# A change to a kernel

A Trainium2 kernel in Tile. Each change is traced through the code before it is run; then its result is given, and at the end why.

## The reference

~~~python
import jax, jax.numpy as jnp
from jax import lax
import numpy as np
D_MODEL = 1024
BATCH = 1
SEQ = 1024
DEPTH = 1
N_META = 16
ATTN_HEADS = 8
HEAD_DIM = D_MODEL // 16
D_ATTN = ATTN_HEADS * HEAD_DIM
CONV_GROUPS = 8
D_CONV = D_MODEL // 2
CONV_WIDTH = 3
D_MIX = D_ATTN + D_CONV
Q_BLOCK = 128
EPS = 1e-6
SPLIT_SIZES = (D_ATTN, D_ATTN, D_ATTN, ATTN_HEADS, D_ATTN, D_CONV, D_CONV, D_CONV, D_CONV)
D_IN = sum(SPLIT_SIZES)
SPLIT_POINTS = tuple(int(s) for s in np.cumsum(SPLIT_SIZES)[:-1])
kernel_name = "hymba_fox_shortconv_hybrid"
def _rmsnorm(x, g):
    xf = x.astype(jnp.float32)
    y = xf * lax.rsqrt(jnp.mean(xf * xf, axis=-1, keepdims=True) + EPS)
    return (y * g.astype(jnp.float32)).astype(x.dtype)
def _group_rmsnorm(y, g, n_groups):
    lead = y.shape[:-1]
    c = y.shape[-1]
    yf = y.astype(jnp.float32).reshape(lead + (n_groups, c // n_groups))
    yf = yf * lax.rsqrt(jnp.mean(yf * yf, axis=-1, keepdims=True) + EPS)
    return (yf.reshape(lead + (c,)) * g.astype(jnp.float32)).astype(y.dtype)
def _fox_attention(q, k, v, cum_logf):
    b, l, h, dh = q.shape
    scale = dh ** -0.5
    key_pos = jnp.arange(l)
    c_keys = jnp.transpose(cum_logf, (0, 2, 1))
    def block(args):
        q_blk, c_blk, t_blk = args
        s = jnp.einsum('bqhd,bkhd->bhqk', q_blk, k,
                       preferred_element_type=jnp.float32) * scale
        s = s + jnp.transpose(c_blk, (0, 2, 1))[..., :, None] - c_keys[:, :, None, :]
        s = jnp.where(key_pos[None, :] <= t_blk[:, None], s, -jnp.inf)
        p = jax.nn.softmax(s, axis=-1)
        return jnp.einsum('bhqk,bkhd->bqhd', p.astype(v.dtype), v)
    out_meta = block((q[:, :N_META], cum_logf[:, :N_META], key_pos[:N_META]))
    n_blk = (l - N_META) // Q_BLOCK
    q_r = jnp.transpose(q[:, N_META:].reshape(b, n_blk, Q_BLOCK, h, dh), (1, 0, 2, 3, 4))
    c_r = jnp.transpose(cum_logf[:, N_META:].reshape(b, n_blk, Q_BLOCK, h), (1, 0, 2, 3))
    t_r = key_pos[N_META:].reshape(n_blk, Q_BLOCK)
    out_r = lax.map(block, (q_r, c_r, t_r))
    out_r = jnp.transpose(out_r, (1, 0, 2, 3, 4)).reshape(b, l - N_META, h, dh)
    return jnp.concatenate([out_meta, out_r], axis=1)
def _causal_depthwise_conv(x, w):
    c = x.shape[-1]
    return lax.conv_general_dilated(
        x, w.reshape(CONV_WIDTH, 1, c).astype(x.dtype),
        window_strides=(1,), padding=[(CONV_WIDTH - 1, 0)],
        dimension_numbers=('NWC', 'WIO', 'NWC'), feature_group_count=c)
def _hybrid_layer(h, norm_g, w_in, b_f, conv_w, attn_norm_g, conv_norm_g, w_out):
    b, l, _ = h.shape
    u = _rmsnorm(h, norm_g)
    proj = jnp.einsum('bld,de->ble', u, w_in)
    q, k, v, f_logit, z_attn, gate_b, gate_c, xc, z_conv = jnp.split(proj, SPLIT_POINTS, axis=-1)
    log_f = jax.nn.log_sigmoid(f_logit.astype(jnp.float32) + b_f.astype(jnp.float32))
    cum_logf = jnp.cumsum(log_f, axis=1)
    shp = (b, l, ATTN_HEADS, HEAD_DIM)
    attn = _fox_attention(q.reshape(shp), k.reshape(shp), v.reshape(shp), cum_logf)
    y_attn = _group_rmsnorm(attn.reshape(b, l, D_ATTN), attn_norm_g, ATTN_HEADS) * jax.nn.silu(z_attn)
    conv = _causal_depthwise_conv(gate_c * xc, conv_w)
    y_conv = _group_rmsnorm(gate_b * conv, conv_norm_g, CONV_GROUPS) * jax.nn.silu(z_conv)
    mix = jnp.concatenate([y_attn, y_conv], axis=-1)
    return h + jnp.einsum('ble,ed->bld', mix, w_out)
def setup_inputs(seed: int = 0) -> dict:
    key = jax.random.key(seed)
    ks = jax.random.split(key, 10)
    f32 = jnp.float32
    x = jax.random.normal(ks[0], (BATCH, SEQ, D_MODEL), f32)
    meta = jax.random.normal(ks[1], (N_META, D_MODEL), f32)
    norm_g = 1.0 + 0.02 * jax.random.normal(ks[2], (DEPTH, D_MODEL), f32)
    w_in = jax.random.normal(ks[3], (DEPTH, D_MODEL, D_IN), f32) * D_MODEL ** -0.5
    b_f = jax.random.uniform(ks[4], (DEPTH, ATTN_HEADS), f32, minval=1.0, maxval=5.0)
    conv_w = jax.random.normal(ks[5], (DEPTH, CONV_WIDTH, D_CONV), f32) * CONV_WIDTH ** -0.5
    attn_norm_g = 1.0 + 0.02 * jax.random.normal(ks[6], (DEPTH, D_ATTN), f32)
    conv_norm_g = 1.0 + 0.02 * jax.random.normal(ks[7], (DEPTH, D_CONV), f32)
    w_out = jax.random.normal(ks[8], (DEPTH, D_MIX, D_MODEL), f32) * D_MIX ** -0.5
    final_norm_g = 1.0 + 0.02 * jax.random.normal(ks[9], (D_MODEL,), f32)
    return {"x": x, "meta": meta, "norm_g": norm_g, "w_in": w_in, "b_f": b_f,
            "conv_w": conv_w, "attn_norm_g": attn_norm_g, "conv_norm_g": conv_norm_g,
            "w_out": w_out, "final_norm_g": final_norm_g}
def reference(x, meta, norm_g, w_in, b_f, conv_w, attn_norm_g, conv_norm_g, w_out, final_norm_g):
    b = x.shape[0]
    meta_b = jnp.broadcast_to(meta.astype(x.dtype)[None], (b, N_META, x.shape[-1]))
    h = jnp.concatenate([meta_b, x], axis=1)
    for layer in range(DEPTH):
        h = _hybrid_layer(h, norm_g[layer], w_in[layer], b_f[layer], conv_w[layer],
                          attn_norm_g[layer], conv_norm_g[layer], w_out[layer])
    return _rmsnorm(h[:, N_META:], final_norm_g)
_drawn_inputs = setup_inputs
def setup_inputs(seed=0):
    import zlib
    import numpy as np
    out = dict(_drawn_inputs(seed))
    spreads = {}
    factors = {'norm_g': 2.755, 'attn_norm_g': 7.539, 'conv_norm_g': 8.0, 'final_norm_g': 2.846}
    for name, (base, spread) in spreads.items():
        noise = np.random.default_rng([zlib.crc32(name.encode()), seed]).standard_normal(out[name].shape)
        drawn = base * np.exp(spread * noise) if base else spread * noise
        out[name] = __import__('jax').numpy.asarray(drawn.astype(out[name].dtype))
    for name, factor in factors.items():
        out[name] = (out[name] * factor).astype(out[name].dtype)
    return out
~~~

## The kernel

This version passes the check below.

~~~python
from contextlib import ExitStack
import concourse.bass as bass
import concourse.tile as tile
from concourse import mybir
from concourse.masks import make_identity
from concourse._compat import with_exitstack
F32 = mybir.dt.float32
BF16 = mybir.dt.bfloat16
F32R = mybir.dt.float32r
AF = mybir.ActivationFunctionType
ALU = mybir.AluOpType
AX = mybir.AxisListType
PSUM = bass.MemoryType.PSUM
DRAM = bass.MemoryType.DRAM
P = 128
L = 1040
NM = 16
S = 1024
D = 1024
KT = 8
HEADS = 8
DH = 64
EPS = 1e-6
NEG = -1.0e30
KCH = ((0, 348), (348, 346), (694, 346))
CCH = ((14, 342), (356, 342), (698, 342))
QCH = ((NM, 512), (NM + 512, 512))
SCH = tuple(tuple((a, b - a) for a, b in zip(e, e[1:])) for e in (
    (0, 144), (0, 272), (0, 400), (0, 264, 528), (0, 328, 656), (0, 392, 784), (0, 456, 912), (0, 346, 692, 1040)))
@with_exitstack
def hybrid_kernel(ctx, tc, hT, h, w_q, w_vf, w_m, w_o, gn, bf, cw, ga, gc, gf, out):
    nc = tc.nc
    R_SIDE = "right"
    TABLES = "natural_log_exp_and_others"
    def f(ap):
        return ap.bitcast(F32)
    def tables():
        tc.keep_in_program_order(nc.scalar.preload_act_table_set(TABLES))
    const = ctx.enter_context(tc.tile_pool(name="const", bufs=1))
    dram = ctx.enter_context(tc.tile_pool(name="dram", bufs=1, space=DRAM))
    tables()
    qd = [dram.tile([2, P, S], F32, name=f"qd{i}") for i in range(4)]
    kd = [dram.tile([2, P, L], F32, name=f"kd{i}") for i in range(4)]
    vd = dram.tile([HEADS, P, 9 * P], F32, name="vd")
    cd = dram.tile([2, HEADS, 9 * P], F32, name="cd")
    yd = [dram.tile([P, S], F32, name=f"yd{i}") for i in range(8)]
    ident = const.tile([P, P], F32, name="ident")
    make_identity(nc, ident)
    ones = const.tile([P, P], F32, name="ones")
    nc.gpsimd.memset(ones, 1.0)
    tri = const.tile([P, P], F32, name="tri")
    nc.gpsimd.affine_select(out=tri, in_=ones, pattern=[[1, P]], compare_op=ALU.is_ge,
                            fill=0.0, base=0, channel_multiplier=-1)
    blk32 = const.tile([P, P], F32, name="blk32")
    nc.gpsimd.memset(blk32, 0.0)
    nc.gpsimd.memset(blk32[0:DH, 0:DH], 1.0 / DH)
    nc.gpsimd.memset(blk32[DH:P, DH:P], 1.0 / DH)
    blk = const.tile([P, P], F32R, name="blk")
    nc.vector.tensor_copy(blk, blk32)
    maskn = const.tile([P, 144], F32, name="maskn")
    nc.gpsimd.memset(maskn, 0.0)
    nc.gpsimd.affine_select(out=maskn, in_=maskn, pattern=[[-1, 144]], compare_op=ALU.is_ge,
                            fill=NEG, base=NM, channel_multiplier=1)
    epst = const.tile([P, 1], F32, name="epst")
    nc.vector.memset(epst, EPS)
    gnt = const.tile([P, KT], F32, name="gnt")
    bft = const.tile([P, HEADS], F32, name="bft")
    cwt = const.tile([P, 4, 3], F32, name="cwt")
    gat = const.tile([P, 4], F32, name="gat")
    gct = const.tile([P, 4], F32, name="gct")
    rtok = const.tile([P, 9], F32, name="rtok")
    rbc = const.tile([P, L], F32, name="rbc")
    r2bc = const.tile([P, L], F32, name="r2bc")
    def rsqrt_small(pool, v, r, tag):
        n = v.shape[-1]
        t = pool.tile([P, n], F32, name=f"{tag}t")
        nc.scalar.activation(t, v, AF.Ln, scale=2.0 ** -40)
        nc.scalar.activation(t, t, AF.Exp, scale=-0.5)
        u = pool.tile([P, n], F32, name=f"{tag}u")
        w = pool.tile([P, n], F32, name=f"{tag}w")
        nc.vector.tensor_scalar_mul(w, v, -0.5 * 2.0 ** -60)
        nc.vector.tensor_mul(u, t, w)
        nc.vector.tensor_mul(u, u, t)
        nc.vector.scalar_tensor_tensor(r, u, 1.5 * 2.0 ** -20, t, ALU.add, ALU.mult)
    def behind(ins):
        tc.keep_in_program_order(ins)
    PIN = True
    def pinned(ins):
        if PIN:
            tc.keep_in_program_order(ins)
    def hi_pool(hi, src):
        nc.gpsimd.tensor_scalar(hi, src, 1.0, 1.0, ALU.mult, ALU.mult)
    def lo_vec(lo, src, hi):
        nc.vector.tensor_tensor(lo, src, f(hi), ALU.subtract)
    xctx = ExitStack()
    xpool = xctx.enter_context(tc.tile_pool(name="xpool", bufs=1, side=R_SIDE))
    wp = xctx.enter_context(tc.tile_pool(name="wp", bufs=2, side=R_SIDE))
    xhi, xlo = [], []
    for k in range(KT):
        xhi.append(xpool.tile([P, L], F32R, name=f"xhi{k}"))
        xlo.append(xpool.tile([P, L], F32R, name=f"xlo{k}"))
    order = [0, 1, 2, 3]
    for i in range(4):
        order += [4 + 4 * i, 5 + 4 * i, 7 + 4 * i] + ([20 + i, 6 + 4 * i] if i < 3 else [6 + 4 * i, 20 + i])
    staged, ready = {}, {}
    def load_w(m):
        staged[m] = wp.tile([P, KT, P], F32, name="wm", bufs=1)
        ins = nc.sync.dma_start(staged[m], w_m[m].rearrange("p (k c) -> p k c", k=KT))
        if m < 4:
            behind(ins)
    def split_w(m):
        ws = staged.pop(m)
        whi = wp.tile([P, KT, P], F32R, name="wmhi")
        wlo = wp.tile([P, KT, P], F32R, name="wmlo")
        hi_pool(whi, ws)
        lo_vec(wlo, ws, whi)
        ready[m] = whi, wlo
    def block_steps(m, chunks, psum, done):
        at = order.index(m)
        nxt = order[at + 1] if at + 1 < len(order) else None
        steps = []
        total = KT * len(chunks)
        for c, (t0, w) in enumerate(chunks):
            box = {}
            for k in range(KT):
                def step(c=c, t0=t0, w=w, k=k, box=box):
                    i = c * KT + k
                    if i == 0 and nxt is not None:
                        load_w(nxt)
                    if i == int(0.4 * total) and nxt is not None:
                        split_w(nxt)
                    if k == 0:
                        box["ps"] = psum()
                    ps = box["ps"]
                    whi, wlo = ready[m]
                    for n, (wt, xt) in enumerate(((whi, xhi[k]), (whi, xlo[k]), (wlo, xhi[k]))):
                        ins = nc.tensor.matmul(ps[:, :w], wt[:, k, :], xt[:, t0:t0 + w],
                                               start=(k == 0 and n == 0), stop=(k == KT - 1 and n == 2))
                        if m >= 4:
                            pinned(ins)
                    if k == KT - 1:
                        done(c, ps)
                steps.append((3 * w / 2400.0, step))
        return steps
    def run(steps):
        for _, s in steps:
            s()
    with ExitStack() as ca:
        ps1 = ca.enter_context(tc.tile_pool(name="ps1", bufs=7, space=PSUM))
        psx = ca.enter_context(tc.tile_pool(name="psx", bufs=1, space=PSUM))
        psum1 = lambda: ps1.tile([P, 512], F32, name="ps")
        kp = ca.enter_context(tc.tile_pool(name="kp", bufs=2))
        qk = ca.enter_context(tc.tile_pool(name="qk", bufs=1))
        st = ca.enter_context(tc.tile_pool(name="st", bufs=2))
        sm = ca.enter_context(tc.tile_pool(name="sm", bufs=1))
        zero = sm.tile([P, 512], BF16, name="zero")
        nc.vector.memset(zero, 0.0)
        pw = psx.tile([P, 512], F32, name="px")
        for i in range(11):
            nc.tensor.matmul(pw, zero[:, :P], zero, start=True, stop=True)
        psq = [[(psx if (m, c) == (3, 1) else ps1).tile([P, 512], F32, name="px" if (m, c) == (3, 1) else "ps")
                for c in range(2)] for m in range(4)]
        with ExitStack() as c1:
            wq = c1.enter_context(tc.tile_pool(name="wq", bufs=3))
            for k in range(KT):
                ws = wq.tile([P, 512], F32, name="ws")
                behind(nc.sync.dma_start(ws, w_q[k * P:(k + 1) * P, :]))
                if k == 0:
                    behind(nc.sync.dma_start(gnt, gn))
                xs = wq.tile([P, L], F32, name="xs")
                whi = wq.tile([P, 512], F32R, name="wqhi")
                wlo = wq.tile([P, 512], F32R, name="wqlo")
                nc.scalar.copy(whi, ws)
                for a, b in ((0, 528), (528, L)) if k == 0 else ((0, L),):
                    behind(nc.sync.dma_start(xs[:, a:b], hT[:, k, a:b]))
                    nc.scalar.activation(xhi[k][:, a:b], xs[:, a:b], AF.Copy, scale=gnt[:, k:k + 1])
                    nc.vector.scalar_tensor_tensor(xlo[k][:, a:b], xs[:, a:b], gnt[:, k:k + 1], f(xhi[k][:, a:b]),
                                                   ALU.mult, ALU.subtract)
                lo_vec(wlo, ws, whi)
                for m in range(4):
                    ms = slice(m * P, (m + 1) * P)
                    for n, (wt, xt) in enumerate(((whi, xhi[k]), (whi, xlo[k]), (wlo, xhi[k]))):
                        for c in range(2):
                            nc.tensor.matmul(psq[m][c], wt[:, ms], xt[:, NM + 512 * c:NM + 512 * c + 512],
                                             start=(k == 0 and n == 0), stop=(k == KT - 1 and n == 2))
            load_w(0)
            split_w(0)
            for t, v in ((bft, bf.broadcast_to([P, HEADS])), (cwt, cw), (gat, ga), (gct, gc)):
                behind(nc.sync.dma_start(t, v))
            qraw = [[qk.tile([P, 512], F32, name=f"qraw{m}{c}") for c in range(2)] for m in range(4)]
            for m in range(4):
                nc.scalar.copy(qraw[m][0], psq[m][0])
                nc.vector.tensor_copy(qraw[m][1], psq[m][1])
            ss = sm.tile([P, 9], F32, name="ss")
            nc.vector.memset(ss, 1.0)
            for j in range(9):
                n = P if j < 8 else NM
                ht = st.tile([P, D], F32, name="ht")
                behind(nc.sync.dma_start(ht[:n], h[j * P:j * P + n, :]))
                nc.scalar.activation(ht[:n], ht[:n], AF.Square, accum_out=ss[:n, j:j + 1])
        nc.vector.tensor_scalar(ss, ss, 1.0 / D, EPS, ALU.mult, ALU.add)
        rsqrt_small(sm, ss, rtok, "x")
        for b in range(3):
            pr = psx.tile([P, 512], F32, name="px")
            w = 512 if b < 2 else NM
            for i in range(4 if b < 2 else 1):
                j = 4 * b + i
                n = P if j < 8 else NM
                nc.tensor.transpose(pr[:, i * P:i * P + n], rtok[:n, j:j + 1].broadcast_to([n, P]), ident[:n, :n])
            nc.vector.tensor_copy(rbc[:, 512 * b:512 * b + w], pr[:, :w])
        nc.scalar.activation(r2bc, rbc, AF.Square)
        wv = ca.enter_context(tc.tile_pool(name="wv", bufs=1))
        vhi = [wv.tile([P, 520], F32R, name=f"wvhi{k}") for k in range(KT)]
        vlo = [wv.tile([P, 520], F32R, name=f"wvlo{k}") for k in range(KT)]
        def k_done(m):
            kf = kp.tile([P, L], F32, name="kf")
            kh = kp.tile([P, L], F32R, name="kh")
            kl = kp.tile([P, L], F32R, name="kl")
            def done(c, ps):
                t0, w = KCH[c]
                cs = slice(t0, t0 + w)
                nc.vector.tensor_mul(kf[:, cs], ps[:, :w], rbc[:, cs])
                nc.scalar.copy(kh[:, cs], kf[:, cs])
                lo_vec(kl[:, cs], kf[:, cs], kh[:, cs])
                if c == 2:
                    nc.sync.dma_start(kd[m][0], f(kh))
                    nc.sync.dma_start(kd[m][1], f(kl))
            return done
        k0 = block_steps(0, KCH, psum1, k_done(0))
        run(k0[:1])
        for k in range(KT):
            ws = st.tile([P, 520], F32, name="wvs")
            behind(nc.sync.dma_start(ws, w_vf[k * P:(k + 1) * P, :]))
            nc.scalar.copy(vhi[k], ws)
            lo_vec(vlo[k], ws, vhi[k])
        run(k0[1:])
        run(block_steps(1, KCH, psum1, k_done(1)))
        for m in range(4):
            for c in range(2):
                qf = qraw[m][c]
                nc.vector.scalar_tensor_tensor(qf, qf, DH ** -0.5, rbc[:, NM + 512 * c:NM + 512 * c + 512],
                                               ALU.mult, ALU.mult)
                qh = st.tile([P, 512], F32R, name="qh")
                ql = st.tile([P, 512], F32R, name="ql")
                nc.scalar.copy(qh, qf)
                lo_vec(ql, qf, qh)
                nc.sync.dma_start(qd[m][0, :, 512 * c:512 * c + 512], f(qh))
                nc.sync.dma_start(qd[m][1, :, 512 * c:512 * c + 512], f(ql))
        fl = wv.tile([P, 9, HEADS], F32, name="fl")
        nc.gpsimd.memset(fl, 0.0)
        for j in range(9):
            n = P if j < 8 else NM
            ts_ = slice(j * P, j * P + n)
            ps = [psum1() for _ in range(2)]
            for k in range(KT):
                for i, (xt, wt) in enumerate(((xhi[k], vhi[k]), (xhi[k], vlo[k]), (xlo[k], vhi[k]))):
                    for c in range(2):
                        nc.tensor.matmul(ps[c][:n, :260], xt[:, ts_], wt[:, 260 * c:260 * c + 260],
                                         start=(k == 0 and i == 0), stop=(k == KT - 1 and i == 2))
            rj = rtok[:n, j:j + 1]
            vt = st.tile([P, HEADS, DH], F32, name="vt")
            if n < P:
                nc.gpsimd.memset(vt, 0.0)
            vflat = vt.rearrange("p h d -> p (h d)")
            nc.scalar.activation(vflat[:n, 0:260], ps[0][:n, :260], AF.Copy, scale=rj)
            nc.scalar.activation(vflat[:n, 260:512], ps[1][:n, :252], AF.Copy, scale=rj)
            nc.vector.scalar_tensor_tensor(fl[:n, j, :], ps[1][:n, 252:260], rj, bft[:n], ALU.mult, ALU.add)
            vv = st.tile([P, HEADS, 2, DH], F32R, name="vv")
            hi_pool(vv[:, :, 0, :], vt)
            lo_vec(vv[:, :, 1, :], vt, vv[:, :, 0, :])
            nc.sync.dma_start(vd[:, :, j * P:(j + 1) * P].rearrange("h p x -> p h x"),
                              f(vv).rearrange("p h a d -> p h (a d)"))
        lf = wv.tile([P, 9, HEADS], F32, name="lf")
        ab = wv.tile([P, 9, HEADS], F32, name="ab")
        acc = wv.tile([P, 9, HEADS], F32, name="acc")
        nc.scalar.activation(ab, fl, AF.Abs)
        nc.scalar.activation(ab, ab, AF.Exp, scale=-1.0)
        nc.scalar.activation(ab, ab, AF.Ln, bias=1.0)
        nc.vector.scalar_tensor_tensor(lf, fl, 0.0, ab, ALU.min, ALU.subtract)
        nc.vector.memset(acc[:, 0, :], 0.0)
        for j in range(1, 9):
            nc.vector.tensor_add(acc[:, j, :], acc[:, j - 1, :], lf[:, j - 1, :])
        run(block_steps(2, KCH, psum1, k_done(2)))
        pc = psx.tile([P, 512], F32, name="px")
        pcv = pc[:, :72].rearrange("p (h j) -> p h j", h=HEADS)
        nc.tensor.matmul(pcv, tri, lf.rearrange("p j h -> p h j"), start=True, stop=False)
        nc.tensor.matmul(pcv, ones, acc.rearrange("p j h -> p h j"), start=False, stop=True)
        cn = wv.tile([P, 72], F32, name="cn")
        nc.vector.tensor_scalar_mul(cn, pc[:, :72], -1.0)
        half = block_steps(3, KCH, psum1, k_done(3))
        run(half[:8])
        pt = psx.tile([P, 512], F32, name="px")
        nc.tensor.transpose(pt[:72, :P], cn, ident)
        ct = wv.tile([72, P], F32, name="ct")
        nc.vector.tensor_copy(ct, pt[:72, :P])
        ch = wv.tile([72, P], F32R, name="ch")
        cl = wv.tile([72, P], F32R, name="cl")
        nc.scalar.copy(ch, ct)
        lo_vec(cl, ct, ch)
        nc.sync.dma_start(cd[0].rearrange("h (j p) -> (h j) p", p=P), f(ch))
        nc.sync.dma_start(cd[1].rearrange("h (j p) -> (h j) p", p=P), f(cl))
        run(half[8:])
    own = ctx.enter_context(tc.tile_pool(name="own", bufs=1, reuse_waits="tile"))
    cp = ExitStack()
    pj = ctx.enter_context(tc.tile_pool(name="pj", bufs=2, space=PSUM, reuse_waits="tile"))
    psm = ctx.enter_context(tc.tile_pool(name="psm", bufs=1, space=PSUM, reuse_waits="tile"))
    psn = ctx.enter_context(tc.tile_pool(name="psn", bufs=2, space=PSUM, reuse_waits="tile"))
    pst = cp.enter_context(tc.tile_pool(name="pst", bufs=2, space=PSUM, reuse_waits="tile"))
    pso = cp.enter_context(tc.tile_pool(name="pso", bufs=1, space=PSUM, reuse_waits="tile"))
    stk = ctx.enter_context(tc.tile_pool(name="stk", bufs=2, reuse_waits="tile"))
    pnp = cp.enter_context(tc.tile_pool(name="pnp", bufs=1, reuse_waits="tile"))
    pp = cp.enter_context(tc.tile_pool(name="pp", bufs=2, reuse_waits="tile"))
    cv_ = xctx.enter_context(tc.tile_pool(name="cv", bufs=1, side=R_SIDE, reuse_waits="tile"))
    psumj = lambda: pj.tile([P, 512], F32, name="pj")
    NORM_LAG = 7.0
    norms, open_norm = [], []
    def norm(y, g, z, res):
        sq = own.tile([P, 512], F32, name="gsq")
        nc.scalar.activation(sq, y, AF.Square)
        sh = own.tile([P, 512], F32R, name="gsh")
        sl = own.tile([P, 512], F32R, name="gsl")
        nc.scalar.copy(sh, sq)
        lo_vec(sl, sq, sh)
        def rest():
            pm = psm.tile([P, 512], F32, name="pm")
            pinned(nc.tensor.matmul(pm, blk, sh, start=True, stop=False))
            pinned(nc.tensor.matmul(pm, blk, sl, start=False, stop=True))
            nc.scalar.activation(sq, pm, AF.Ln, bias=epst[:, 0:1])
            nc.scalar.activation(sq, sq, AF.Exp, scale=-0.5)
            nc.vector.tensor_mul(sq, sq, y)
            nc.vector.scalar_tensor_tensor(res, sq, g, z, ALU.mult, ALU.mult)
        return rest
    def tick(x):
        if open_norm:
            open_norm[1] -= x
            if open_norm[1] <= 0.0:
                open_norm[0]()
                open_norm.clear()
        elif norms:
            open_norm.extend((norms.pop(0)(), NORM_LAG))
    def flush():
        while norms or open_norm:
            tick(1e3)
    def silu(z):
        a = own.tile([P, 512], F32, name="otmp")
        nc.scalar.activation(a, z, AF.Abs)
        nc.scalar.activation(a, a, AF.Exp, scale=-1.0)
        nc.scalar.activation(a, a, AF.Ln, bias=1.0)
        nc.vector.scalar_tensor_tensor(a, z, 0.0, a, ALU.min, ALU.subtract)
        nc.scalar.activation(a, a, AF.Exp)
        nc.vector.tensor_mul(z, z, a)
    zsil, heads, outs, gated, soon = {}, {}, {}, set(), []
    filler = []
    late = []
    for i in range(4):
        box = {}
        def c_done(c, ps, box=box):
            if c == 0:
                box["cx"] = cv_.tile([P, 1026], F32, name="cx")
            t0, w = CCH[c]
            nc.vector.tensor_mul(box["cx"][:, t0 - 14:t0 - 14 + w], ps[:, :w], r2bc[:, t0:t0 + w])
        def x_done(c, ps, box=box, i=i):
            cx = box["cx"]
            t0, w = CCH[c]
            sl = slice(t0 - 14, t0 - 14 + w)
            nc.vector.tensor_mul(cx[:, sl], ps[:, :w], cx[:, sl])
            if c == 2:
                cv = box["cv"] = cv_.tile([P, S], F32, name="cv")
                nc.gpsimd.tensor_scalar(cv, cx[:, 2:1026], cwt[:, i, 2:3], 1.0, ALU.mult, ALU.mult)
                nc.vector.scalar_tensor_tensor(cv, cx[:, 1:1025], cwt[:, i, 1:2], cv, ALU.mult, ALU.add)
                nc.vector.scalar_tensor_tensor(cv, cx[:, 0:1024], cwt[:, i, 0:1], cv, ALU.mult, ALU.add)
                nc.vector.tensor_mul(cv, cv, rbc[:, NM:L])
        def b_done(c, ps, box=box):
            cs = slice(512 * c, 512 * c + 512)
            nc.vector.tensor_mul(box["cv"][:, cs], ps, box["cv"][:, cs])
        def zc_done(c, ps, box=box):
            if c == 0:
                box["zc"] = cv_.tile([P, S], F32, name="zc")
            nc.vector.tensor_mul(box["zc"][:, 512 * c:512 * c + 512], ps, rbc[:, NM + 512 * c:NM + 512 * c + 512])
            silu(box["zc"][:, 512 * c:512 * c + 512])
        def z_done(c, ps, box=box, i=i):
            if c == 0:
                zsil[i] = own.tile([P, S], F32, name="zs", bufs=2)
            nc.vector.tensor_mul(zsil[i][:, 512 * c:512 * c + 512], ps, rbc[:, NM + 512 * c:NM + 512 * c + 512])
            silu(zsil[i][:, 512 * c:512 * c + 512])
            if c == 1:
                gated.add(len(gated))
                finish_soon()
        def fin(c, box=box, i=i):
            cs = slice(512 * c, 512 * c + 512)
            def go():
                y = own.tile([P, 512], F32, name="gy", bufs=2)
                rest = norm(box["cv"][:, cs], gct[:, i:i + 1], box["zc"][:, cs], y)
                def end():
                    rest()
                    nc.sync.dma_start(yd[4 + i][:, cs], y)
                return end
            norms.insert(0, go)
        mine = block_steps(4 + 4 * i, CCH, psumj, c_done)
        for at, s in late:
            mine[at:at] = [(0.0, s)]
        gate = block_steps(20 + i, QCH, psumj, z_done)
        last = block_steps(6 + 4 * i, QCH, psumj, b_done)
        mine += block_steps(5 + 4 * i, CCH, psumj, x_done) + block_steps(7 + 4 * i, QCH, psumj, zc_done)
        if i < 3:
            mine += gate + last
        else:
            for todo, at, c in ((last, 11, 0), (gate, 2, 1)):
                todo.insert(at, (0.0, lambda fin=fin, c=c: fin(c)))
            mine += last + gate
        filler += mine
        late = [(9, lambda fin=fin: fin(1)), (3, lambda fin=fin: fin(0))]
    ORDER = (4, 5, 6, 0, 1, 2, 7, 3)
    whi, wlo, mhi, mlo = {}, {}, {}, {}
    queue, ahead = {}, []
    rooms = ["q1", "k1", "q2", "k2"] * 7
    def room():
        name = rooms.pop(0)
        return f(stk.tile([P, S if name[0] == "q" else L], F32R, name=name)[:, 0:S])
    def room_v():
        return stk.tile([P, 9, P], F32R, name="v2")[:, 0:8, :].rearrange("p j x -> p (j x)")
    def fetch(e):
        queue[e] = room(), room()
        nc.sync.dma_start(queue[e][0], w_o[e * P:(e + 1) * P, :])
        nc.sync.dma_start(queue[e][1], yd[e])
    def out_tiles(pool, e, *parts):
        for d, name in parts:
            d[e] = pool.tile([P, D], F32R, name=f"{name}{e}")
    def load_out(e):
        w, y = queue.pop(e)
        nc.scalar.copy(whi[e], w)
        nc.gpsimd.tensor_tensor(wlo[e], w, f(whi[e]), ALU.subtract)
        nc.scalar.copy(mhi[e], y)
        lo_vec(mlo[e], y, mhi[e])
        for _ in range(2):
            if ahead:
                ahead.pop(0)()
    S_AT = ((0.0, 0.7), (0.0, 0.5), (0.0, 0.8))
    T_AT = 0.04
    V_LAG = 2
    WAIT = 1.0
    LEFT = 8.0
    FAST = 2.0
    HEAD = 6.0
    pn = [pnp.tile([P, (j + 2) * P if j % 4 < 3 else (j + 1) * P + NM], F32, name=f"pn{j}") for j in range(8)]
    nmx, smx = [], []
    for c in range(2):
        nmx.append(pnp.tile([P, 4, 3], F32, name=f"nmx{c}"))
        smx.append(pnp.tile([P, 4, 3], F32, name=f"smx{c}"))
        nc.gpsimd.memset(nmx[c], -NEG)
        nc.gpsimd.memset(smx[c], 0.0)
    def load_head(hd):
        m, e = divmod(hd, 2)
        es = slice(DH * e, DH * e + DH)
        q1 = stk.tile([P, S], F32R, name="q1")
        q2 = stk.tile([P, S], F32R, name="q2")
        k1 = stk.tile([P, L], F32R, name="k1")
        k2 = stk.tile([P, L], F32R, name="k2")
        v2 = stk.tile([P, 9, P], F32R, name="v2")
        nc.gpsimd.memset(f(q2[DH:DH + 2, :]), 1.0)
        nc.sync.dma_start(f(q1[0:DH]), qd[m][0, es, :])
        nc.sync.dma_start(f(k1[0:DH]), kd[m][0, es, :])
        nc.sync.dma_start(f(q1[DH:P]), qd[m][1, es, :])
        nc.sync.dma_start(f(k1[DH:P]), kd[m][0, es, :])
        nc.sync.dma_start(f(q2[0:DH]), qd[m][0, es, :])
        nc.sync.dma_start(f(k2[0:DH]), kd[m][1, es, :])
        nc.sync.dma_start(f(k2[DH:DH + 2, :]), cd[:, hd, 0:L])
        nc.sync.dma_start(f(v2).rearrange("p j x -> p (j x)"), vd[hd])
        heads[hd] = q1, q2, k1, k2, v2
    load_head(0)
    def s_step(hd, j, i):
        q1, q2, k1, k2, _ = heads[hd]
        c = j // 4
        k0, w = SCH[j][i]
        last = i == len(SCH[j]) - 1
        qs, ks = slice(j * P, j * P + P), slice(k0, k0 + w)
        ps = psn.tile([P, 512], F32, name="pn")
        pinned(nc.tensor.matmul(ps[:, :w], q1[:, qs], k1[:, ks], start=True, stop=False))
        pinned(nc.tensor.matmul(ps[:, :w], q2[:DH + 2, qs], k2[:DH + 2, ks], start=False, stop=True))
        if last:
            nc.vector.tensor_add(ps[:, w - 144:w], ps[:, w - 144:w], maskn)
        at = (slice(None), j % 4, slice(i, i + 1))
        nc.vector.tensor_reduce(nmx[c][at], ps[:, :w], AX.X, ALU.max, negate=True)
        nc.scalar.activation(pn[j][:, ks], ps[:, :w], AF.Exp, bias=nmx[c][at], accum_out=smx[c][at])
    def s_end(c):
        mx = pnp.tile([P, 4], F32, name="mx")
        nc.vector.tensor_reduce(mx, nmx[c], AX.X, ALU.min)
        e = pnp.tile([P, 4, 3], F32, name="e")
        nc.gpsimd.tensor_tensor(e, mx.unsqueeze(2).broadcast_to([P, 4, 3]), nmx[c], ALU.subtract)
        nc.scalar.activation(e, e, AF.Exp)
        t = pnp.tile([P, 4, 3], F32, name="t")
        nc.gpsimd.tensor_mul(t, e, smx[c])
        s = pnp.tile([P, 4], F32, name="s")
        nc.gpsimd.tensor_add(s, t[:, :, 0], t[:, :, 1])
        nc.gpsimd.tensor_add(s, s, t[:, :, 2])
        nc.vector.reciprocal(s, s)
        fc = pnp.tile([P, 4, 3], F32, name="fc", bufs=2)
        nc.gpsimd.tensor_mul(fc, e, s.unsqueeze(2).broadcast_to([P, 4, 3]))
        for i in range(3):
            for j in range(4 * c, 4 * c + 4):
                if i < len(SCH[j]):
                    k0, w = SCH[j][i]
                    nc.gpsimd.tensor_scalar(pn[j][:, k0:k0 + w], pn[j][:, k0:k0 + w], fc[:, j % 4, i:i + 1], 1.0,
                                            ALU.mult, ALU.mult)
    def t_step(c, kt, box):
        kn = NM if kt == 4 * c + 4 else P
        ks = slice(kt * P, kt * P + kn)
        pt = pst.tile([P, 512], F32, name="pt")
        at = 512
        for j in range(4 * c + 3, max(4 * c, kt) - 1, -1):
            at = (j - 4 * c) * P
            pinned(nc.tensor.transpose(pt[:kn, at:at + P], pn[j][:, ks], ident))
        if kt > 4 * c:
            at -= 32
            pinned(nc.tensor.transpose(pt[:kn, at:at + 32], pn[kt - 1][96:P, ks], ident[96:P, 96:P]))
        ph = pp.tile([P, 512], F32R, name="ph")
        pl = pp.tile([P, 512], F32R, name="pl")
        nc.scalar.copy(ph[:kn, at:], pt[:kn, at:])
        lo_vec(pl[:kn, at:], pt[:kn, at:], ph[:kn, at:])
        box[kt] = kn, at, ph, pl
    def v_step(hd, c, kt, box):
        kn, at, ph, pl = box.pop(kt)
        v2 = heads[hd][4]
        if kt == 0:
            box["po"] = pso.tile([P, 512], F32, name="po")
        po = box["po"]
        for i, t in enumerate((ph, pl)):
            pinned(nc.tensor.matmul(po[:, at:], v2[:kn, kt, :], t[:kn, at:],
                                    start=(kt == 0 and i == 0), stop=(kt == 4 * c + 4 and i == 1)))
    def fold(hd, c, box):
        m, e = divmod(hd, 2)
        if (m, "o") not in outs:
            outs[m, "o"] = own.tile([P, S], F32, name="o", bufs=2)
        o = outs[m, "o"]
        po = box["po"]
        a, b = (slice(0, DH), slice(DH, P)) if e == 0 else (slice(DH, P), slice(0, DH))
        tmp = own.tile([P, 512], F32, name="otmp")
        nc.scalar.copy(tmp[a], po[b])
        nc.vector.tensor_tensor(o[a, 512 * c:512 * c + 512], po[a], tmp[a], ALU.add)
    def attn_finish(m, c):
        cs = slice(512 * c, 512 * c + 512)
        def go():
            y = own.tile([P, 512], F32, name="gy", bufs=2)
            rest = norm(outs[m, "o"][:, cs], gat[:, m:m + 1], zsil[m][:, cs], y)
            def end():
                rest()
                nc.sync.dma_start(yd[m][:, cs], y)
            return end
        norms.append(go)
    def finish_soon(m=None, c=None):
        if m is not None:
            soon.append((m, c))
        while soon and soon[0][0] in gated:
            attn_finish(*soon.pop(0))
    for j in range(8):
        if j % 4 < 3:
            nc.gpsimd.memset(pn[j][:, (j + 1) * P + NM:], 0.0)
    def spread(steps, todo, lo, hi):
        whole = sum(x for x, _ in todo) or 1.0
        at = 0.0
        for x, s in todo:
            steps.append((lo + (hi - lo) * (at + x / 2) / whole, x, s))
            at += x
    stages = []
    for g in range(-1, 2 * HEADS):
        steps = []
        if g >= 0 and g % 2 == 0 and g // 2 + 1 < HEADS:
            steps.append((0.0, 0.0, lambda hd=g // 2 + 1: load_head(hd)))
        if g + 1 < 2 * HEADS:
            hd, c = (g + 1) // 2, g % 2
            todo = [(2 * SCH[j][i][1] / 2400.0 + 0.06, lambda hd=hd, j=j, i=i: s_step(hd, j, i))
                    for j in range(4 * c, 4 * c + 4) for i in range(len(SCH[j]))]
            lo, hi = S_AT[g % 2 if g >= 0 else 2]
            spread(steps, todo, lo, hi)
            steps.append((hi, 0.0 if g >= 0 else WAIT, lambda c=c: s_end(c)))
        if g >= 0:
            hd, c = g // 2, 1 - g % 2
            box = {}
            tv = []
            nk = 4 * c + 5
            for kt in range(nk + V_LAG):
                if kt < nk:
                    w = 512 - max(0, (kt - 4 * c) * P - 32)
                    tv.append((w / 1200.0, lambda c=c, kt=kt, box=box: t_step(c, kt, box)))
                if kt >= V_LAG:
                    w = 512 - max(0, (kt - V_LAG - 4 * c) * P - 32)
                    tv.append((w / 1200.0, lambda hd=hd, c=c, kt=kt - V_LAG, box=box: v_step(hd, c, kt, box)))
            spread(steps, tv, T_AT, 0.985)
            steps.append((0.99, 0.0, lambda hd=hd, c=c, box=box: fold(hd, c, box)))
            if g > 0 and (g - 1) % 4 >= 2:
                steps.append((0.05, 0.43, lambda m=(g - 1) // 4, c=g % 2: finish_soon(m, c)))
        stages.append([(x, s) for _, x, s in sorted(steps, key=lambda t: t[0])])
    def weave(main, units, head, left):
        rest = sum(x for x, _ in main)
        more = sum(x for x, _ in units) - left
        owed = head
        for x, s in [(0.0, lambda: None)] + main:
            owed += x * more / max(rest, 0.1)
            rest -= x
            s()
            tick(x)
            while units and owed > 0.0:
                y, u = units.pop(0)
                u()
                tick(y)
                more -= y
                owed -= y
    stages[-1].insert(0, (0.0, lambda: [fetch(e) for e in ORDER[:3]]))
    weave([t for st_ in stages for t in st_], filler, HEAD, LEFT)
    finish_soon(3, 0)
    cp.close()
    mixa = ctx.enter_context(tc.tile_pool(name="mixa", bufs=1, reuse_waits="tile"))
    st = ctx.enter_context(tc.tile_pool(name="st6", bufs=3, reuse_waits="tile"))
    ps6 = ctx.enter_context(tc.tile_pool(name="ps6", bufs=3, space=PSUM, reuse_waits="tile"))
    cells = [(t, c, 512) for t in range(7) for c in (0, 512)] + [(7, 0, 512), (7, 512, 256), (7, 768, 256)]
    AHEAD = 7
    hhs, s2s, held = {}, {}, {}
    def residual(t):
        if t not in hhs:
            hhs[t] = room()
            nc.sync.dma_start(hhs[t], h[NM + t * P:NM + (t + 1) * P, :])
    def open_cell(n):
        if n % 7 < 2:
            held[n] = psumj()
        elif n % 7 < 4:
            held[n] = psn.tile([P, 512], F32, name="pn")
        else:
            held[n] = ps6.tile([P, 512], F32, name="p6")
    def out_mm(n, es):
        t, c0, w = cells[n]
        tt, cs = slice(t * P, t * P + P), slice(c0, c0 + w)
        for e in es:
            for i, (a, b) in enumerate(((mhi[e], whi[e]), (mhi[e], wlo[e]), (mlo[e], whi[e]))):
                nc.tensor.matmul(held[n][:, :w], a[:, tt], b[:, cs], start=(e == ORDER[0] and i == 0),
                                 stop=(e == ORDER[-1] and i == 2))
    def finish(n):
        t, c0, w = cells[n]
        ps, hh = held.pop(n), hhs[t]
        at, of = (c0 > 0) + (c0 > 512), 2 if t < 7 else 3
        if at == 0:
            s2s[t] = st.tile([P, 3], F32, name="s2")
        cs = slice(c0, c0 + w)
        nc.vector.tensor_add(hh[:, cs], ps[:, :w], hh[:, cs])
        sq = own.tile([P, 512], F32, name="otmp" if at else "gsq")
        nc.scalar.activation(sq[:, :w], hh[:, cs], AF.Square, accum_out=s2s[t][:, at:at + 1])
        if at < of - 1:
            nc.vector.tensor_mul(hh[:, cs], hh[:, cs], gft[:, cs])
            return
        s1 = st.tile([P, 1], F32, name="s1")
        nc.vector.tensor_reduce(s1, s2s[t][:, :of], AX.X, ALU.add)
        nc.vector.tensor_scalar(s1, s1, 1.0 / D, EPS, ALU.mult, ALU.add)
        r1 = st.tile([P, 1], F32, name="r1")
        rsqrt_small(st, s1, r1, "f")
        rows = slice(t * P, (t + 1) * P)
        nc.scalar.activation(hh[:, 0:512], hh[:, 0:512], AF.Copy, scale=r1)
        if c0 > 512:
            nc.gpsimd.tensor_scalar(hh[:, 512:c0], hh[:, 512:c0], r1, 1.0, ALU.mult, ALU.mult)
        nc.vector.scalar_tensor_tensor(hh[:, cs], hh[:, cs], r1, gft[:, cs], ALU.mult, ALU.mult)
        nc.sync.dma_start(out[rows, 512:], hh[:, 512:])
        nc.sync.dma_start(out[rows, 0:512], hh[:, 0:512])
    w_parts, m_parts = ((whi, "whi"), (wlo, "wlo")), ((mhi, "mhi"), (mlo, "mlo"))
    out_tiles(mixa, 4, *w_parts, *m_parts)
    out_tiles(mixa, 5, w_parts[0], *m_parts)
    wlo[5] = room_v()
    ahead += [(lambda e=e: fetch(e)) if i == 0 else (lambda: None) for e in ORDER[4:] for i in range(2)]
    ahead += [(lambda t=t: residual(t)) for t in range(8)]
    fetch(ORDER[3])
    for e in ORDER[:2]:
        load_out(e)
    for x, u in filler:
        u()
        tick(x)
    ring = [2, 3, 4, 5, 6, 0, 1]
    for n in ring:
        open_cell(n)
    for e in ORDER[:2]:
        for n in ring:
            out_mm(n, [e])
            tick(FAST)
    xctx.close()
    wo = ctx.enter_context(tc.tile_pool(name="wo", bufs=1, side=R_SIDE, reuse_waits="tile"))
    for e in (6, 0, 1, 3, 7):
        out_tiles(wo, e, *w_parts, *m_parts)
    out_tiles(wo, 2, *w_parts)
    gft = f(room_v())
    nc.sync.dma_start(gft, gf.broadcast_to([P, D]))
    for e in ORDER[2:]:
        if e == 2:
            mhi[2] = own.tile([P, S], F32, name="zs", bufs=2).bitcast(F32R)
            mlo[2] = own.tile([P, S], F32, name="o", bufs=2).bitcast(F32R)
        load_out(e)
        for n in ring:
            out_mm(n, [e])
            tick(FAST)
    for n in range(len(cells)):
        if n >= AHEAD:
            residual(cells[n][0])
            open_cell(n)
            out_mm(n, ORDER)
        finish(n)
_COLS = {"q": 0, "k": 512, "v": 1024, "f": 1536, "z": 1544, "b": 2056, "c": 2568, "x": 3080, "zc": 3592}
def kernel(x, meta, norm_g, w_in, b_f, conv_w, attn_norm_g, conv_norm_g, w_out, final_norm_g):
    import numpy as np
    import concourse.bacc as bacc
    from concourse.bass_utils import run_bass_kernel_spmd
    def a(v):
        return np.asarray(v)
    w = a(w_in)[0]
    h = np.concatenate([a(meta), a(x)[0]], axis=0)
    blocks = [_COLS["k"] + P * i for i in range(4)]
    for i in range(4):
        blocks += [_COLS[n] + P * i for n in ("c", "x", "b", "zc")]
    blocks += [_COLS["z"] + P * i for i in range(4)]
    w_m = np.stack([w[:, c:c + P].reshape(KT, P, P).transpose(1, 0, 2).reshape(P, KT * P) for c in blocks])
    cols = lambda v: np.ascontiguousarray(v.reshape(-1, P).T)
    arrays = {
        "hT": h.T.reshape(KT, P, L).transpose(1, 0, 2),
        "h": h,
        "w_q": w[:, 0:512],
        "w_vf": w[:, 1024:1544],
        "w_m": w_m,
        "w_o": a(w_out)[0],
        "gn": cols(a(norm_g)[0]),
        "bf": a(b_f)[0:1],
        "cw": a(conv_w)[0].reshape(3, 4, P).transpose(2, 1, 0),
        "ga": cols(a(attn_norm_g)[0]),
        "gc": cols(a(conv_norm_g)[0]),
        "gf": a(final_norm_g)[None, :],
    }
    nc = bacc.Bacc("TRN2", target_bir_lowering=False, num_devices=1)
    feed, args = {}, []
    for name, v in arrays.items():
        v = np.ascontiguousarray(v)
        feed[f"in_{name}"] = v
        args.append(nc.dram_tensor(f"in_{name}", v.shape, mybir.dt.from_np(v.dtype), kind="ExternalInput").ap())
    args.append(nc.dram_tensor("out_0", (S, D), F32, kind="ExternalOutput").ap())
    with tile.TileContext(nc, schedule_with_timeline_sim=True) as tc:
        hybrid_kernel(tc, *args)
    r = run_bass_kernel_spmd(nc, [feed], core_ids=[0])
    return r.results[0]["out_0"].reshape(1, S, D)
~~~

## The check

Each version is built for the chip and then run in the instruction-level simulator with its race detector on. The run must end, and the outputs must be finite and agree with the reference within bounds. A version can fail by a data race, a semaphore race, a deadlock, NaN or inf, wrong values, a read of memory that it has not written, or a refusal by the build. The simulator fills memory that was never written with NaN and refuses most reads of bytes that still belong to an earlier tile. Tile gives a tile its slot at its first write; tiles of one tag take their slots in the order in which the code first writes them, while other ready work may be reordered; a deadlock over slots is found when the kernel is built. The race detector takes semaphore waits and drains, with what follows from them, as order. Queue order serves between TensorE's matmuls and transposes, except in the row-tile case below; on another engine it does not order a compute instruction's write after an earlier compute instruction's read, whatever the distance. It also counts as data races, when nothing orders them, two engines on one PSUM bank and 32-partition quadrant, reads included; two matmuls from different row tiles of one tiling mode into one bank and quadrant; and two Pool instructions in which different Q7 cores both read or both write the same 16 partitions, the cores being counted from each operand's start partition. A wait on an engine's compute instruction covers its earlier compute instructions. Most reads of SBUF or PSUM bytes last written under another tensor's name are refused, padding included.

## Change 1, to the kernel above

~~~diff
--- before.py
+++ after.py
@@ -85,6 +85,11 @@
     def behind(ins):
         tc.keep_in_program_order(ins)
     PIN = True
+    PINO = True
+    def after(ins, name):
+        tc.add_manual_dep(ins.ins, name, mybir.DependencyInfo(
+            mybir.DependencyClass.NoSync, mybir.DependencyReason.SCHED_ONLY), reason="pace")
+    out_marks = []
     def pinned(ins):
         if PIN:
             tc.keep_in_program_order(ins)
@@ -303,17 +308,17 @@
     own = ctx.enter_context(tc.tile_pool(name="own", bufs=1, reuse_waits="tile"))
     cp = ExitStack()
     pj = ctx.enter_context(tc.tile_pool(name="pj", bufs=2, space=PSUM, reuse_waits="tile"))
-    psm = ctx.enter_context(tc.tile_pool(name="psm", bufs=1, space=PSUM, reuse_waits="tile"))
-    psn = ctx.enter_context(tc.tile_pool(name="psn", bufs=2, space=PSUM, reuse_waits="tile"))
-    pst = cp.enter_context(tc.tile_pool(name="pst", bufs=2, space=PSUM, reuse_waits="tile"))
-    pso = cp.enter_context(tc.tile_pool(name="pso", bufs=1, space=PSUM, reuse_waits="tile"))
+    BUFS = 3, 2, 1
+    psn = cp.enter_context(tc.tile_pool(name="psn", bufs=BUFS[0], space=PSUM, reuse_waits="tile"))
+    pst = cp.enter_context(tc.tile_pool(name="pst", bufs=BUFS[1], space=PSUM, reuse_waits="tile"))
+    pso = cp.enter_context(tc.tile_pool(name="pso", bufs=BUFS[2], space=PSUM, reuse_waits="tile"))
     stk = ctx.enter_context(tc.tile_pool(name="stk", bufs=2, reuse_waits="tile"))
     pnp = cp.enter_context(tc.tile_pool(name="pnp", bufs=1, reuse_waits="tile"))
     pp = cp.enter_context(tc.tile_pool(name="pp", bufs=2, reuse_waits="tile"))
     cv_ = xctx.enter_context(tc.tile_pool(name="cv", bufs=1, side=R_SIDE, reuse_waits="tile"))
     psumj = lambda: pj.tile([P, 512], F32, name="pj")
     NORM_LAG = 7.0
-    norms, open_norm = [], []
+    norms, open_norm, written = [], [], []
     def norm(y, g, z, res):
         sq = own.tile([P, 512], F32, name="gsq")
         nc.scalar.activation(sq, y, AF.Square)
@@ -322,7 +327,8 @@
         nc.scalar.copy(sh, sq)
         lo_vec(sl, sq, sh)
         def rest():
-            pm = psm.tile([P, 512], F32, name="pm")
+            pm = (outs["psm"].tile([P, 512], F32, name="pm") if "psm" in outs else
+                  psumj())
             pinned(nc.tensor.matmul(pm, blk, sh, start=True, stop=False))
             pinned(nc.tensor.matmul(pm, blk, sl, start=False, stop=True))
             nc.scalar.activation(sq, pm, AF.Ln, bias=epst[:, 0:1])
@@ -394,6 +400,7 @@
                 def end():
                     rest()
                     nc.sync.dma_start(yd[4 + i][:, cs], y)
+                    written.append(4 + i)
                 return end
             norms.insert(0, go)
         mine = block_steps(4 + 4 * i, CCH, psumj, c_done)
@@ -412,36 +419,44 @@
         late = [(9, lambda fin=fin: fin(1)), (3, lambda fin=fin: fin(0))]
     ORDER = (4, 5, 6, 0, 1, 2, 7, 3)
     whi, wlo, mhi, mlo = {}, {}, {}, {}
-    queue, ahead = {}, []
-    rooms = ["q1", "k1", "q2", "k2"] * 7
-    def room():
-        name = rooms.pop(0)
+    wanted, rooms, done = [], [], []
+    def room(what):
+        name = ("q1", "k1", "q2", "k2")[len(rooms) % 4]
+        rooms.append(what)
         return f(stk.tile([P, S if name[0] == "q" else L], F32R, name=name)[:, 0:S])
     def room_v():
         return stk.tile([P, 9, P], F32R, name="v2")[:, 0:8, :].rearrange("p j x -> p (j x)")
-    def fetch(e):
-        queue[e] = room(), room()
-        nc.sync.dma_start(queue[e][0], w_o[e * P:(e + 1) * P, :])
-        nc.sync.dma_start(queue[e][1], yd[e])
+    def fetch():
+        for what in list(wanted):
+            if len(rooms) >= 8 and rooms[-8] not in done:
+                return
+            kind, i = what
+            if kind == "y" and written.count(i) < 2:
+                continue
+            wanted.remove(what)
+            loaded[what] = room(what)
+            nc.sync.dma_start(loaded[what], w_o[i * P:(i + 1) * P, :] if kind == "w" else
+                              yd[i] if kind == "y" else h[NM + i * P:NM + (i + 1) * P, :])
+    loaded = {}
     def out_tiles(pool, e, *parts):
         for d, name in parts:
             d[e] = pool.tile([P, D], F32R, name=f"{name}{e}")
     def load_out(e):
-        w, y = queue.pop(e)
-        nc.scalar.copy(whi[e], w)
+        w, y = loaded["w", e], loaded["y", e]
+        for ins in (nc.scalar.copy(whi[e], w), nc.scalar.copy(mhi[e], y)):
+            if out_marks:
+                after(ins, out_marks[-1])
         nc.gpsimd.tensor_tensor(wlo[e], w, f(whi[e]), ALU.subtract)
-        nc.scalar.copy(mhi[e], y)
         lo_vec(mlo[e], y, mhi[e])
-        for _ in range(2):
-            if ahead:
-                ahead.pop(0)()
+        done.extend((("w", e), ("y", e)))
+        fetch()
     S_AT = ((0.0, 0.7), (0.0, 0.5), (0.0, 0.8))
-    T_AT = 0.04
+    T_AT = 0.08
     V_LAG = 2
-    WAIT = 1.0
-    LEFT = 8.0
-    FAST = 2.0
-    HEAD = 6.0
+    WAIT = (0.0, 0.5, 4.0)
+    LEFT = 3.0
+    FAST = 0.7
+    HEAD = 12.0
     pn = [pnp.tile([P, (j + 2) * P if j % 4 < 3 else (j + 1) * P + NM], F32, name=f"pn{j}") for j in range(8)]
     nmx, smx = [], []
     for c in range(2):
@@ -545,6 +560,7 @@
             def end():
                 rest()
                 nc.sync.dma_start(yd[m][:, cs], y)
+                written.append(m)
             return end
         norms.append(go)
     def finish_soon(m=None, c=None):
@@ -572,7 +588,7 @@
                     for j in range(4 * c, 4 * c + 4) for i in range(len(SCH[j]))]
             lo, hi = S_AT[g % 2 if g >= 0 else 2]
             spread(steps, todo, lo, hi)
-            steps.append((hi, 0.0 if g >= 0 else WAIT, lambda c=c: s_end(c)))
+            steps.append((hi, WAIT[g % 2 if g >= 0 else 2], lambda c=c: s_end(c)))
         if g >= 0:
             hd, c = g // 2, 1 - g % 2
             box = {}
@@ -605,25 +621,21 @@
                 tick(y)
                 more -= y
                 owed -= y
-    stages[-1].insert(0, (0.0, lambda: [fetch(e) for e in ORDER[:3]]))
+    wanted += [(kind, e) for e in ORDER for kind in ("w", "y")] + [("h", t) for t in range(8)]
+    stages[-1].insert(0, (0.0, fetch))
     weave([t for st_ in stages for t in st_], filler, HEAD, LEFT)
     finish_soon(3, 0)
     cp.close()
     mixa = ctx.enter_context(tc.tile_pool(name="mixa", bufs=1, reuse_waits="tile"))
     st = ctx.enter_context(tc.tile_pool(name="st6", bufs=3, reuse_waits="tile"))
-    ps6 = ctx.enter_context(tc.tile_pool(name="ps6", bufs=3, space=PSUM, reuse_waits="tile"))
+    ps6 = ctx.enter_context(tc.tile_pool(name="ps6", bufs=5, space=PSUM, reuse_waits="tile"))
+    outs["psm"] = ctx.enter_context(tc.tile_pool(name="psm", bufs=1, space=PSUM, reuse_waits="tile"))
     cells = [(t, c, 512) for t in range(7) for c in (0, 512)] + [(7, 0, 512), (7, 512, 256), (7, 768, 256)]
     AHEAD = 7
-    hhs, s2s, held = {}, {}, {}
-    def residual(t):
-        if t not in hhs:
-            hhs[t] = room()
-            nc.sync.dma_start(hhs[t], h[NM + t * P:NM + (t + 1) * P, :])
+    s2s, held = {}, {}
     def open_cell(n):
         if n % 7 < 2:
             held[n] = psumj()
-        elif n % 7 < 4:
-            held[n] = psn.tile([P, 512], F32, name="pn")
         else:
             held[n] = ps6.tile([P, 512], F32, name="p6")
     def out_mm(n, es):
@@ -631,11 +643,14 @@
         tt, cs = slice(t * P, t * P + P), slice(c0, c0 + w)
         for e in es:
             for i, (a, b) in enumerate(((mhi[e], whi[e]), (mhi[e], wlo[e]), (mlo[e], whi[e]))):
-                nc.tensor.matmul(held[n][:, :w], a[:, tt], b[:, cs], start=(e == ORDER[0] and i == 0),
-                                 stop=(e == ORDER[-1] and i == 2))
+                ins = nc.tensor.matmul(held[n][:, :w], a[:, tt], b[:, cs], start=(e == ORDER[0] and i == 0),
+                                       stop=(e == ORDER[-1] and i == 2))
+                if PINO and n < AHEAD:
+                    pinned(ins)
+        return ins.ins.name
     def finish(n):
         t, c0, w = cells[n]
-        ps, hh = held.pop(n), hhs[t]
+        ps, hh = held.pop(n), loaded["h", t]
         at, of = (c0 > 0) + (c0 > 512), 2 if t < 7 else 3
         if at == 0:
             s2s[t] = st.tile([P, 3], F32, name="s2")
@@ -658,13 +673,12 @@
         nc.vector.scalar_tensor_tensor(hh[:, cs], hh[:, cs], r1, gft[:, cs], ALU.mult, ALU.mult)
         nc.sync.dma_start(out[rows, 512:], hh[:, 512:])
         nc.sync.dma_start(out[rows, 0:512], hh[:, 0:512])
+        done.append(("h", t))
+        fetch()
     w_parts, m_parts = ((whi, "whi"), (wlo, "wlo")), ((mhi, "mhi"), (mlo, "mlo"))
     out_tiles(mixa, 4, *w_parts, *m_parts)
     out_tiles(mixa, 5, w_parts[0], *m_parts)
     wlo[5] = room_v()
-    ahead += [(lambda e=e: fetch(e)) if i == 0 else (lambda: None) for e in ORDER[4:] for i in range(2)]
-    ahead += [(lambda t=t: residual(t)) for t in range(8)]
-    fetch(ORDER[3])
     for e in ORDER[:2]:
         load_out(e)
     for x, u in filler:
@@ -673,28 +687,30 @@
     ring = [2, 3, 4, 5, 6, 0, 1]
     for n in ring:
         open_cell(n)
-    for e in ORDER[:2]:
-        for n in ring:
-            out_mm(n, [e])
+    for i, e in enumerate(ORDER):
+        if i == 2:
+            xctx.close()
+            wo = ctx.enter_context(tc.tile_pool(name="wo", bufs=1, side=R_SIDE, reuse_waits="tile"))
+            for d in (6, 0, 1, 3, 7):
+                out_tiles(wo, d, *w_parts, *m_parts)
+            out_tiles(wo, 2, *w_parts)
+            load_out(ORDER[2])
+        for k, n in enumerate(ring):
+            name = out_mm(n, [e])
             tick(FAST)
-    xctx.close()
-    wo = ctx.enter_context(tc.tile_pool(name="wo", bufs=1, side=R_SIDE, reuse_waits="tile"))
-    for e in (6, 0, 1, 3, 7):
-        out_tiles(wo, e, *w_parts, *m_parts)
-    out_tiles(wo, 2, *w_parts)
-    gft = f(room_v())
-    nc.sync.dma_start(gft, gf.broadcast_to([P, D]))
-    for e in ORDER[2:]:
-        if e == 2:
-            mhi[2] = own.tile([P, S], F32, name="zs", bufs=2).bitcast(F32R)
-            mlo[2] = own.tile([P, S], F32, name="o", bufs=2).bitcast(F32R)
-        load_out(e)
-        for n in ring:
-            out_mm(n, [e])
-            tick(FAST)
+            fetch()
+            if k == 0:
+                out_marks.append(name)
+                if 2 <= i < 7:
+                    if ORDER[i + 1] == 2:
+                        mhi[2] = own.tile([P, S], F32, name="zs", bufs=2).bitcast(F32R)
+                        mlo[2] = own.tile([P, S], F32, name="o", bufs=2).bitcast(F32R)
+                    load_out(ORDER[i + 1])
+        if i == 2:
+            gft = f(room_v())
+            nc.sync.dma_start(gft, gf.broadcast_to([P, D]))
     for n in range(len(cells)):
         if n >= AHEAD:
-            residual(cells[n][0])
             open_cell(n)
             out_mm(n, ORDER)
         finish(n)
~~~

### Trace

1. Hunks in order.
 - New `PINO`, `after` (a NoSync manual dependency) and `out_marks`.
 - PSUM pools: `psm` leaves the attention phase. `psn` goes to 3 buffers inside `cp`, with `pst` 2 and `pso` 1.
 - `rest()` takes `pm` from `pj` until `outs["psm"]` exists.
 - `written` records each `yd` half that has been stored.
 - `rooms`/`fetch` become a demand list over tags q1, k1, q2, k2.
 - `load_out` reads `loaded` and marks two ACT copies.
 - Pacing constants change: `T_AT`, `WAIT`, `LEFT`, `FAST`, `HEAD`.
 - `ps6` goes to 5 buffers, plus a late `psm`; `psn` is no longer used by cells.
 - Ring matmuls are pinned, and loads run one `e` ahead.

2. PSUM count. Attention: pj 2 + psn 3 + pst 2 + pso 1 = 8 banks. After `cp.close()`: pj 2 + ps6 5 + psm 1 = 8. Ring cells 2..6 fill the five ps6 slots, and cells 0 and 1 take pj. Cells 7 and 8 reuse pj only after `finish(0)` and `finish(1)`; 9..13 use ps6; 14 and 15 use pj; 16 uses ps6. The counts fit exactly.

3. Can `pm` in pj deadlock with an open block chunk? A chunk holds one pj slot across its 24 pinned matmuls, and `pm` is emitted between its steps. `pm` needs the other slot, whose previous reader (the preceding chunk's `done`, or an earlier `pm`'s Ln) is already emitted. A 512-wide chunk lasts 8·0.64 = 5.12 of filler plus about 3 of main ticks, so two `pm` tiles can fall into one chunk. The second then wants the slot the first released through its own `nc.scalar.activation(sq, pm, AF.Ln, ...)`. Slots come from a free pool, so the open chunk's slot is not demanded. The next chunk opens after that `pm`, whose reader needs nothing later. Closed.

4. Does the new pacing break the single-buffer tiles? `zc` and `cv` of block i need the norms of block i-1 emitted first. Those are inserted at steps 3 and 9 of the c block. `cv` is rewritten 20.5 filler units in, about 33 ticks with main included. Worst case is a residual 7 plus two norms of 7, about 21. `zs` and `o` have 2 buffers: zsil[2] (filler near 133) needs m=0's norms, queued at g=3 and 4; o[3] at g=12 needs m=1's, queued at g=7 and 8. These are met.

5. What has been written when `fetch` first runs, at the start of g=15? Filler totals about 205 and main about 114. After `HEAD` 12 the rate is near 1.67, and g=15 has about 2.8 of main left, so roughly 4.6 + 3 = 7.6 of filler remains. That lies inside the last gate block. Conv block 2's norms were inserted near filler 155 and m=2's at g=11 and 12. Four norms take about 28 ticks against some 80 available. So y4, y5, y6, y0, y1 and y2 are complete; y7 is nearly so; y3 is not.

6. First fetch: w4, y4, w5, y5, w6, y6, w0, y0 fill eight rooms. The next test, `rooms[-8] not in done`, sees w4 and returns. Do head tiles still sit there? Head 7's last `s_step` is at g=14, so every q/k reader is emitted earlier; g=15 only uses v2. `load_out(4)` then admits w1 and y1; `load_out(5)` admits w2 and y2.

7. Suspicion: `continue` on an unwritten y lets later h tiles take all rooms, so `loaded["y", 3]` would be a missing key. By hand:
 - Filler ends about 10 ticks after the first fetch; conv 3's second norm closes before that. The last z step gates m=3 and queues (3,1) and (3,0).
 - `FAST` = 0.7: (3,1) closes near ring tick 11, (3,0) opens near 12 and closes near 22 or 23.
 - `load_out(6)` at i=2 frees two rooms: w7, y7.
 - `load_out(0)` after tick 15 frees two: w3, then y3 is skipped and h0 enters.
 - `load_out(1)` after tick 22: either y3 plus h1, or h1 plus h2.
 - `load_out(2)` after tick 29 frees w2 and y2; y3 still heads the list and enters at the latest here, then h3.
 - `load_out(7)` admits two h tiles; `load_out(3)` at i=6, k=0 finds y3.
 The remaining h tiles: w3's room goes to another, and later requests stop at h0 until `finish` marks it. `finish` of cell 1 appends ("h", 0) and fetches, so h7 arrives well before cell 14. No missing key and no hang. A slip of a few ticks is absorbed, since y3 has until tick 36 and w2/y2 and w7/y7 free rooms at 29 and 36.

8. Is `yd` read before it is stored? `written.append` follows both stores' `dma_start`, and fetch demands a count of 2. The read is thus emitted after the writes to the DRAM tile, and Tile orders it by the tracked dependency. The same applies to room reuse: `done` is extended after every reader is emitted.

9. Tail tiles. `mhi[2]` and `mlo[2]` are now created at i=4, k=0, after tick 29; the norm reading zsil[3] and o[3] was emitted by 23, and zsil[2]/o[2] much earlier. `gft` takes the second v2 slot at the end of i=2, after head 7's last `v_step`; wlo[5] took head 6's. The `wo` tiles open after `xctx.close()` with all filler emitted. `gsq` in `finish` comes after the last norm. All readers precede.

10. `after`: the copy of `load_out(ORDER[i+1])` points at the last matmul of e=ORDER[i] on the first ring cell, already issued and not fed by that copy. With ring pinning, the chain mark → copy → next e stays forward. Norm matmuls pinned between ring matmuls depend only on earlier ACT/DVE work. The sync queue's fetches wait on earlier copies. No cycle follows. `ins.ins.name` and `SCHED_ONLY` rest on builder lines not printed.

11. Names: `done`, `loaded`, `written` and `wanted` are bound before first call; `block_steps` has its own `done` parameter; `fin` binds `i` as a default. No capture by the new `i`, `e`, `k` loops reaches deferred closures.

12. Forecast: no fault follows from the printed lines. The riskiest new access is the y3 load behind early h tiles; it is closed by `wanted` keeping y3 first and `load_out(2)` freeing two rooms after both halves are written. A slot cycle through the shared pj is the residual risk.

Verdict before the run: it passes the check (chance of passing: 80 in 100).

### Result

The version passed the check.

## Why change 1 passed

A near version produced NaN or inf:

~~~text
NonfiniteError: yd3_74 has 65536 nan elements, 50%
~~~

From that version to this one (the hunks that bear on the fault; 5 others are left out):

~~~diff
--- before.py
+++ after.py
@@ -319,5 +319,5 @@
     psumj = lambda: pj.tile([P, 512], F32, name="pj")
     NORM_LAG = 7.0
-    norms, open_norm = [], []
+    norms, open_norm, written = [], [], []
     def norm(y, g, z, res):
         sq = own.tile([P, 512], F32, name="gsq")
@@ -419,20 +420,28 @@
     ORDER = (4, 5, 6, 0, 1, 2, 7, 3)
     whi, wlo, mhi, mlo = {}, {}, {}, {}
-    queue, ahead = {}, []
-    rooms = ["q1", "k1", "q2", "k2"] * 7
-    def room():
-        name = rooms.pop(0)
+    wanted, rooms, done = [], [], []
+    def room(what):
+        name = ("q1", "k1", "q2", "k2")[len(rooms) % 4]
+        rooms.append(what)
         return f(stk.tile([P, S if name[0] == "q" else L], F32R, name=name)[:, 0:S])
     def room_v():
         return stk.tile([P, 9, P], F32R, name="v2")[:, 0:8, :].rearrange("p j x -> p (j x)")
-    def fetch(e):
-        queue[e] = room(), room()
-        nc.sync.dma_start(queue[e][0], w_o[e * P:(e + 1) * P, :])
-        nc.sync.dma_start(queue[e][1], yd[e])
+    def fetch():
+        for what in list(wanted):
+            if len(rooms) >= 8 and rooms[-8] not in done:
+                return
+            kind, i = what
+            if kind == "y" and written.count(i) < 2:
+                continue
+            wanted.remove(what)
+            loaded[what] = room(what)
+            nc.sync.dma_start(loaded[what], w_o[i * P:(i + 1) * P, :] if kind == "w" else
+                              yd[i] if kind == "y" else h[NM + i * P:NM + (i + 1) * P, :])
+    loaded = {}
     def out_tiles(pool, e, *parts):
         for d, name in parts:
             d[e] = pool.tile([P, D], F32R, name=f"{name}{e}")
     def load_out(e):
-        w, y = queue.pop(e)
+        w, y = loaded["w", e], loaded["y", e]
         for ins in (nc.scalar.copy(whi[e], w), nc.scalar.copy(mhi[e], y)):
             if out_marks:
@@ -440,11 +449,10 @@
         nc.gpsimd.tensor_tensor(wlo[e], w, f(whi[e]), ALU.subtract)
         lo_vec(mlo[e], y, mhi[e])
-        for _ in range(2):
-            if ahead:
-                ahead.pop(0)()
+        done.extend((("w", e), ("y", e)))
+        fetch()
     S_AT = ((0.0, 0.7), (0.0, 0.5), (0.0, 0.8))
-    T_AT = 0.04
+    T_AT = 0.08
     V_LAG = 2
-    WAIT = 4.0
+    WAIT = (0.0, 0.5, 4.0)
     LEFT = 3.0
     FAST = 0.7
@@ -553,4 +561,5 @@
                 rest()
                 nc.sync.dma_start(yd[m][:, cs], y)
+                written.append(m)
             return end
         norms.append(go)
@@ -613,5 +622,6 @@
                 more -= y
                 owed -= y
-    stages[-1].insert(0, (0.0, lambda: [fetch(e) for e in ORDER[:3]]))
+    wanted += [(kind, e) for e in ORDER for kind in ("w", "y")] + [("h", t) for t in range(8)]
+    stages[-1].insert(0, (0.0, fetch))
     weave([t for st_ in stages for t in st_], filler, HEAD, LEFT)
     finish_soon(3, 0)
@@ -668,10 +674,10 @@
         nc.sync.dma_start(out[rows, 512:], hh[:, 512:])
         nc.sync.dma_start(out[rows, 0:512], hh[:, 0:512])
+        done.append(("h", t))
+        fetch()
     w_parts, m_parts = ((whi, "whi"), (wlo, "wlo")), ((mhi, "mhi"), (mlo, "mlo"))
     out_tiles(mixa, 4, *w_parts, *m_parts)
     out_tiles(mixa, 5, w_parts[0], *m_parts)
     wlo[5] = room_v()
-    ahead += [(lambda e=e: fetch(e)) if i == 0 else (lambda: None) for e in ORDER[4:] for i in range(2)]
-    ahead += [(lambda t=t: residual(t)) for t in range(8)]
     for e in ORDER[:2]:
         load_out(e)
@@ -689,9 +695,9 @@
                 out_tiles(wo, d, *w_parts, *m_parts)
             out_tiles(wo, 2, *w_parts)
-            fetch(ORDER[3])
             load_out(ORDER[2])
         for k, n in enumerate(ring):
             name = out_mm(n, [e])
             tick(FAST)
+            fetch()
             if k == 0:
                 out_marks.append(name)
~~~

The fragile access is the load of `yd[3]` into a room. Its second half is stored only by the `(3, 0)` norm, which `tick(FAST)` with `FAST = 0.7` finishes near ring tick 22.

In the near version `ahead` held one `fetch(e)` per `load_out`: 1, 2, 7, 3. The fourth call, `load_out(0)`, comes after ring tick 15, so `fetch(3)` was issued while only the first stored half, columns 512 to 1023, existed. The unwritten half is 128 × 512 = 65536 elements, matching "yd3_74 has 65536 nan elements, 50%". That columns 0 to 511 were the missing half is likely; the message does not say.

Now `if kind == "y" and written.count(i) < 2: continue` keeps y3 in `wanted` until both halves have been stored, and `fetch()` is retried after every ring tick. At tick 15 y3 is skipped and h0 enters. y3 enters at tick 22 or, at the latest, 29, ahead of `load_out(3)` after tick 43.

The rule comes from the code and message: Tile orders a read only after writes already issued in program order. The kernel before the change used the same fixed list; its `FAST` of 2.0 closed `(3, 0)` near tick 9, before `fetch(3)` at tick 21.

On a chip. No chip run of this version is shown, and a pass in the simulator leaves that open.

The trace in hindsight. Step 7 decided it: y3 skipped, kept first in the list, and admitted by tick 29. Its ring ticks recount correctly.

Step 5 is false in one number: "some 80 available". From filler 155 to the first fetch (about 197.3) is 42 filler plus 25 main, about 68 ticks; from g=11 it is about 74. Four norms still fit in about 28.

The result settles the doubts left open in step 10 (`ins.ins.name`, `SCHED_ONLY`) and the shared `pj` slot-cycle risk of step 12, for this build in the simulator only. Step 10 rested on unprinted builder lines.

To carry over. When a change alters pacing that emits stores late, count the emission point of each store against that of the load reading it; a tracked dependency cannot cover a store issued after its read.
